# A change to a kernel

A Trainium2 kernel in raw Bass for eight cores. Each change is traced through the code before it is run; then its result is given, and at the end why.

## The inputs

From the reference program:

~~~python
D_MODEL = 1024
BATCH = 8
SEQ = 4096
DEPTH = 4
N_MIXERS = 2
ROPE_THETA = 10000.0
NORM_EPS = 1e-6
A_HEADS = 16
A_HEAD_DIM = 64
A_WIDTH = A_HEADS * A_HEAD_DIM
A_GROUPS = ((128, 1), (512, 4), (2048, 16))
A_N_GROUPS = len(A_GROUPS)
A_QKV_COLS = A_N_GROUPS * 3 * A_WIDTH
A_IN_COLS = A_QKV_COLS + A_WIDTH
B_HEADS = 16
B_KV_HEADS = 4
B_HEAD_DIM = 64
B_WIDTH = B_HEADS * B_HEAD_DIM
B_KV_WIDTH = B_KV_HEADS * B_HEAD_DIM
IDX_HEADS = 8
IDX_DIM = 64
TOPK_MAX = 256
Q_BLOCK = 128
B_SPLITS = (B_WIDTH, B_KV_WIDTH, B_KV_WIDTH, IDX_HEADS * IDX_DIM, IDX_DIM, IDX_HEADS, B_WIDTH)
B_IN_COLS = sum(B_SPLITS)
N_A_LAYERS = (DEPTH + 1) // 2
N_B_LAYERS = DEPTH // 2
def setup_inputs(seed: int = 0) -> dict:
    key = jax.random.key(seed)
    ks = jax.random.split(key, 12)
    f32 = jnp.float32
    x = jax.random.normal(ks[0], (BATCH, SEQ, D_MODEL), f32)
    c = jax.random.normal(ks[1], (BATCH, D_MODEL), f32)
    offset = jax.random.randint(ks[2], (BATCH, 1), 0, 4096, dtype=jnp.int32)
    positions = (offset + jnp.arange(SEQ, dtype=jnp.int32)[None, :]).astype(jnp.int32)
    norm_g = 1.0 + 0.02 * jax.random.normal(ks[3], (DEPTH, D_MODEL), f32)
    ada_w = 0.02 * jax.random.normal(ks[4], (DEPTH, D_MODEL, 3 * D_MODEL), f32)
    ada_b = 0.02 * jax.random.normal(ks[5], (DEPTH, 3 * D_MODEL), f32)
    a_w_in = jax.random.normal(ks[6], (N_A_LAYERS, D_MODEL, A_IN_COLS), f32) * (D_MODEL ** -0.5)
    a_w_out = jax.random.normal(ks[7], (N_A_LAYERS, A_WIDTH, D_MODEL), f32) * (A_WIDTH ** -0.5)
    b_w_in = jax.random.normal(ks[8], (N_B_LAYERS, D_MODEL, B_IN_COLS), f32) * (D_MODEL ** -0.5)
    b_w_out = jax.random.normal(ks[9], (N_B_LAYERS, B_WIDTH, D_MODEL), f32) * (B_WIDTH ** -0.5)
    final_g = 1.0 + 0.02 * jax.random.normal(ks[10], (D_MODEL,), f32)
    return {'x': x, 'c': c, 'positions': positions, 'norm_g': norm_g, 'ada_w': ada_w,
            'ada_b': ada_b, 'a_w_in': a_w_in, 'a_w_out': a_w_out, 'b_w_in': b_w_in,
            'b_w_out': b_w_out, 'final_g': final_g}
~~~

## The kernel

This version passes the check below. Parts that the changes do not touch are left out, as marked.

~~~python
import numpy as np
import ml_dtypes
import concourse.bass as bass
import concourse.mybir as mybir
from concourse.bass_utils import run_bass_kernel_spmd
from contextlib import ExitStack
F32 = mybir.dt.float32
BF16 = mybir.dt.bfloat16
I32 = mybir.dt.int32
U8 = mybir.dt.uint8
ALU = mybir.AluOpType
AF = mybir.ActivationFunctionType
AX = mybir.AxisListType.X
S = 4096
# ... lines 15 to 71 left out
    for hp in range(8):
# ... lines 73 to 114 left out
class Mem:
    def __init__(self, sb, off, end):
        self.sb, self.off, self.end = sb, off, end
    def get(self, n, dt):
        size = n * ESZ[dt]
        v = self.sb[:, self.off // 2:(self.off + size) // 2]
        self.off += (size + 255) // 256 * 256
        assert self.off <= self.end, (self.off, self.end)
        return v if dt == BF16 else v.bitcast(dt)
    def ring(self, count, n, dt):
        return [self.get(n, dt) for _ in range(count)]
class Waits:
    def __init__(self, e, sem, at):
        self.e, self.sem, self.at, self.seen = e, sem, at, {}
    def wait_ge(self, name, key):
        v = self.at[name][key]
        if self.seen.get(name, 0) < v:
            self.seen[name] = v
            self.e.wait_ge(self.sem[name], v)
# ... lines 134 to 145 left out
NRP = 3
COMPUTE = ("ci", "x", "sw", "v", "gt", "S", "P", "bS", "bP", "bex", "wi", "is", "o", "tr", "md",
           "qb", "ve", "ex", "th", "ndc", "sq", "sqr", "uta", "rl", "ca", "wtk", "tbs", "aca",
# ... lines 149 to 155 stand in the diff
def merged(a, b):
    ta, tb = sum(w for w, _ in a) or 1.0, sum(w for w, _ in b) or 1.0
    i = j = 0
    ca = cb = 0.0
    out = []
    while i < len(a) or j < len(b):
# ... lines 162 to 170 left out
class Prog:
# ... lines 172 to 174 left out
        self.at = {n: {} for n in COMPUTE + DMAS}
# ... lines 176 to 178 left out
    def mark(self, name, key, times=1):
        assert key not in self.at[name], (name, key)
        self.top[name] += times * (16 if name in DMAS else 1)
        self.at[name][key] = self.top[name]
        self.newest[name] = key
    def sg(self, name, key, times=1):
        by = 16 if name in DMAS else 1
        self.made[name] += by * times
        assert self.made[name] == self.at[name][key], (name, key, self.made[name], self.at[name][key])
        return self.sem[name], by
    def last(self, *names):
        return [(n, self.newest[n]) for n in names if n in self.newest]
    def build(self):
# ... lines 192 to 195 left out
        self.pos = dt("pos", [1, S], I32, kind="ExternalInput").ap()
# ... lines 197 to 201 left out
        self.awin = dt("awin", [2, 8, 10, 128, 8, 128], F32, kind="ExternalInput").ap()
# ... lines 203 to 207 left out
        self.out = dt("out", [S, D], F32, kind="ExternalOutput").ap()
        self.yTd = dt("yT_scr", [D, S], BF16, kind="Internal").ap()
        self.gbd = dt("gb_scr", [4, 128, D], F32, kind="Internal").ap()
        self.QTd = dt("QT_scr", [32, 128, 8, 128], BF16, kind="Internal").ap()
        self.QiTd = dt("QiT_scr", [8, 128, 4, 512], BF16, kind="Internal").ap()
        self.GTd = dt("GT_scr", [32, 64, 16, 128], BF16, kind="Internal").ap()
# ... lines 214 to 219 stand in the diff
            self.cb = es.enter_context(nc.sbuf_tensor("cbs", [128, CB_N], BF16))
            self.cf = es.enter_context(nc.sbuf_tensor("cfs", [128, CF_N], F32))
            self.sm = es.enter_context(nc.sbuf_tensor("small", [128, 512], F32))
# ... lines 223 to 227 left out
            self.sem = {n: es.enter_context(nc.semaphore(f"s_{n}")) for n in COMPUTE + DMAS if self.top[n]}
            block = es.enter_context(nc.Block())
            @block.tensor
            def _(e):
                self.tensor_program(e, Waits(e, self.sem, self.at))
            @block.scalar
            def _(e):
                self.scalar_program(e, Waits(e, self.sem, self.at))
            @block.vector
            def _(e):
                self.vector_program(e, Waits(e, self.sem, self.at))
            @block.gpsimd
            def _(e):
                self.gpsimd_program(e, Waits(e, self.sem, self.at))
            @block.sync
            def _(e):
                self.sync_program(e, Waits(e, self.sem, self.at))
# ... lines 245 to 247 left out
    def psb(self, bank, n=1):
        return self.ps[:, bank * 512:(bank + n) * 512]
    def lay_out(self):
        SB = self.SB
        self.UT = Mem(SB, UT_OFF, TAB_OFF).get(32768, BF16)
        self.UT3 = self.UT.rearrange("p (k t) -> p k t", k=8)
        self.TAB = Mem(SB, TAB_OFF, REG_OFF).get(8192, BF16)
        m = Mem(SB, REG_OFF, SIDE_OFF)
# ... lines 256 to 262 stand in the diff
        m = Mem(SB, SIDE_OFF, SIDE_END)
        self.b_yq = m.get(1024, BF16)
        self.b_dc = m.get(16, F32)
        m = Mem(SB, SIDE_END, REG_END)
        self.qb = m.ring(2, 512, BF16)
        m.get(1024, BF16)
        self.o_fg = Mem(SB, m.off, REG_END).get(1024, F32)
        self.t1 = m.ring(NRP, 512, F32)
# ... lines 271 to 282 left out
        q0, k0, v0 = m.get(4096, BF16), m.get(4096, BF16), m.get(4096, BF16)
        q1, k1, v1 = m.get(4096, BF16), m.get(4096, BF16), m.get(4096, BF16)
        self.a_QT, self.a_KT, self.a_V = [q0, q1], [k0, k1], [v0, v1]
        self.a_nd = m.get(8192, F32)
        self.a_PT = m.ring(3, 1024, BF16)
        self.a_yb = m.ring(2, 512, BF16)
# ... lines 289 to 314 left out
        self.b_qi = m.get(2048, BF16)
        self.b_rl = m.ring(3, 1024, F32)
        m = Mem(SB, TAB_OFF + 4 * K1, REG_OFF)
        self.b_junk0 = (m.get(4096, U8), m.get(4096, BF16))
        m = Mem(SB, REG_OFF, SIDE_OFF)
        self.b_junk1 = (m.get(4096, U8), m.get(4096, BF16))
    def plan_all(self):
# ... lines 322 to 328 stand in the diff
        self.xjoin = []
        self.join = []
# ... lines 331 to 347 left out
    def pp(self):
        self.npp += 1
        return (self.npp - 1) % 4
# ... lines 351 to 353 left out
    def piece(self, kind, ap):
        k = len(self.pieces)
        slot = sum(p["kind"] == "in" for p in self.pieces) % NWB
        self.pieces.append(dict(k=k, kind=kind, ap=ap, slot=slot, end=None))
        return k
    def place_pieces(self):
# ... lines 360 to 362 left out
        for i, st in enumerate(self.steps):
# ... lines 364 to 393 left out
        order = {"C": 0, "L": 1}
        for i, st in enumerate(self.steps):
# ... lines 396 to 411 left out
    def add(self, k, **kw):
        kw["k"] = k
        self.steps.append(kw)
        return kw
# ... lines 416 to 476 left out
        self.join = self.last("ld", "md", "xh", "sq", "tr", "uta", "utd", "gbs")
# ... lines 478 to 500 left out
    def st_x(self, l, piece, tc, dst):
# ... lines 502 to 504 left out
        st = dict(k="X", l=l, piece=piece, tc=tc, bank=b, free=list(self.bank[b]), i=i, tab=list(self.tab) + self.xjoin)
# ... lines 506 to 509 left out
        self.bank[b] = [("t2", i)]
        self.pieces[piece]["end"] = ("x", i)
        b2 = self.pp()
        nx = dict(k="R", i=i, tc=tc, dst=dst, bank=b2)
        return st, nx
    def st_r(self, nx):
# ... lines 516 to 521 left out
        if nx["dst"][0] == "ob":
            self.plan_ob(nx, 1)
        return nx
    def plan_ob(self, st, times):
        slot = self.nob % 2
        st["o"], st["oslot"], st["oprev"] = self.nob, slot, self.obn[slot]
        self.nob += 1
        self.mark(f"ob{slot}", st["o"], times)
# ... lines 530 to 536 stand in the diff
        def emit_proj(s):
            kind, u, tc = s
            hp, g = order[u]
            first = u < 2
            if kind == "V":
                if tc == 0:
                    s_piece[0] = self.piece("in", self.awin[la, hp, 3 * g + 2])
# ... lines 544 to 558 left out
            st = self.add("AX", l=l, u=u0 + u, g=g, tp=tp, half=half, j=j, piece=s_piece[0], kind=kind, bank=b[0],
                          free=list(self.bank[b[half]]), tab=self.tab + self.xjoin)
# ... lines 561 to 575 left out
            if tp == 3:
                pend.append(dict(k="AL", u=u0 + u, qk="QK".index(kind), last=[(f"xs{i % 3}", i) for i in (j - 2, j - 1, j)],
                                 join=self.join0 if first else []))
        def flush():
            while pend:
                st = pend.pop(0)
                if st["k"] == "AL":
                    self.mark(f"aq{st['u'] % 2}", (st["u"], st["qk"]), 4)
                self.steps.append(st)
# ... lines 585 to 591 stand in the diff
            d = DIL[g]
            nb = 32 // d
            U = u0 + u
            if kind == "S":
                self.add("S", l=l, u=U, s=j, g=g, free=list(self.bank[4] + self.bank[5]),
                         join=self.join0 if u == 0 else [])
# ... lines 598 to 602 left out
                if n >= 3:
                    self.aprev[U, j] = (u0 + (n - 3) // 16, min((n - 3) % 16 + 1, 15))
                self.bank[4] = [("ex", (U, j))]
                self.bank[5] = []
                return
            self.add("P", l=l, u=U, s=j, g=g, free=list(self.bank[6] + self.bank[7]))
# ... lines 609 to 638 stand in the diff
        def att_steps(u):
            out = []
            for s in range(17):
                if s < 16:
                    out.append((1.0, ("S", u, s)))
# ... lines 644 to 649 left out
        for u in range(24):
            nxt = proj_steps(u + 1) if u + 1 < 24 else self.wob_steps(l, [("S", (u0 + 22, 15))] + self.last("ad", "xs0", "xs1", "xs2"))
            for s in merged(att_steps(u), nxt):
                if s[0] in ("S", "P"):
                    emit_att(s)
                elif s[0] == "W":
# ... lines 656 to 664 stand in the diff
        return [(1.0, ("W", l, kc)) for kc in range(8)]
    def emit_w(self, s):
        _, l, kc = s
        w = self.awout if l % 2 == 0 else self.bwout
        p = self.piece("out", w[l // 2].rearrange("(k p) n -> p k n", p=128)[:, kc, :])
# ... lines 670 to 682 left out
    def plan_out(self, l, src, nxt, order, ahead=0):
# ... lines 684 to 688 left out
        for q in range(9):
            if q < 8:
                tc = order[q]
                for t4 in range(4):
# ... lines 693 to 698 left out
                    free = []
# ... lines 700 to 729 left out
        self.join = self.last("o", "tr", "ha", "sq", "xh", "uta", "utd", "wob", "hs0", "hs1", "hs2", "hs3", "hs4", "hs5", "hs6", "hs7")
# ... lines 731 to 734 left out
    def plan_b(self, l, src, last):
        lb = l // 2
        bw = self.bwin[lb]
        self.join0 = self.join
# ... lines 739 to 744 left out
        def rope(pc, dst):
            k = self.piece("in", bw[pc])
            for tc in range(8):
                st, nx = self.st_x(l, k, tc, dst)
# ... lines 749 to 766 left out
        self.bank[b] = [("wtk", l)]
        self.pieces[k]["end"] = ("wi", l)
        return self.plan_batt(l, bw, src, last)
    def plan_batt(self, l, bw, src, last):
# ... lines 771 to 792 left out
        def tick():
            clock[0] += 1
            while fin and fin[0][0] <= clock[0]:
                step_d(*fin.pop(0)[2])
# ... lines 797 to 846 left out
        def emit_bg(s):
# ... lines 848 to 852 left out
            elif kind == "I":
                _, n, t, c0, h = s
# ... lines 855 to 857 left out
                b, free = pair()
                key = (l, n, t, h, c0)
                self.add("I", l=l, n=n, t=t, h=h, c=c0, cw=cw, i=i, bank=b, free=free, rfree=relu[i % 3], key=key,
                         prev=ia_prev.get((t, c0)) if h else None,
# ... lines 862 to 910 left out
        def emit_s(i):
# ... lines 912 to 915 left out
            b, free = pair()
# ... lines 917 to 1004 left out
        order = list(range(7, -1, -1))
# ... lines 1006 to 1009 left out
        self.join = self.last("bS", "bP", "is", "bex", "rl", "ca", "aca", "ia", "u", "mk", "acd", "rc", "y6", "g5",
                              "d1", "d3", "yq", "ql0", "ql1", "qil")
# ... lines 1012 to 1014 left out
    def tensor_program(self, e, w):
        for st in self.steps:
# ... lines 1017 to 1024 left out
                self.pe_v(e, w, st)
            elif k == "S":
                self.pe_a_scores(e, w, st)
# ... lines 1028 to 1034 stand in the diff
                self.pe_transposes(e, w, st)
            elif k == "O":
                self.pe_out(e, w, st)
# ... lines 1038 to 1050 left out
        for name, key in events:
# ... lines 1052 to 1056 left out
    def pe_chunk(self, e, w, st, name, key, tc=None):
        tc = st["tc"] if tc is None else tc
        w3 = self.wbuf(st["piece"])
        w.wait_ge("cast", st["piece"])
        w.wait_ge("uta", (st["l"], tc, 5))
        w.wait_ge("utd", (st["l"], tc, 7))
        for name_, key_ in st["free"]:
            w.wait_ge(name_, key_)
        for kc in range(8):
            mm = e.matmul(self.psb(st["bank"]), lhsT=w3[:, kc, :], rhs=self.UT3[:, kc, tc * 512:(tc + 1) * 512],
                          start=(kc == 0), stop=(kc == 7))
        mm.then_inc(*self.sg(name, key))
# ... lines 1069 to 1071 left out
        bank = self.psb(st["bank"] + half)
# ... lines 1073 to 1076 left out
        for name, key in st["free"]:
# ... lines 1078 to 1088 left out
        for name, key in st["free"]:
            w.wait_ge(name, key)
        e.matmul(self.psb(st["bank"]), lhsT=self.cb[:, CB_SWAP:CB_SWAP + 128], rhs=self.qb[i % 2], start=True,
                 stop=True).then_inc(*self.sg("sw", i))
# ... lines 1093 to 1101 left out
        for name, key in st["free"]:
# ... lines 1103 to 1107 left out
                mm = e.matmul(self.psb(st["bank"])[:, jj * 128:(jj + 1) * 128],
                              lhsT=UTd[:, kc, r_, b_ * 128:(b_ + 1) * 128], rhs=w3[:, kc, :],
                              start=(kc == 0), stop=(kc == 7))
# ... lines 1111 to 1121 left out
        for name, key in st["free"]:
# ... lines 1123 to 1139 left out
        for name, key in st["free"]:
# ... lines 1141 to 1167 left out
        for name, key in st["free"]:
            w.wait_ge(name, key)
        for kc in range(8):
            mm = e.matmul(self.psb(st["bank"]), lhsT=cbc[:, kc, :], rhs=ws[:, kc, :], start=(kc == 0), stop=(kc == 7))
# ... lines 1172 to 1208 left out
        for name, key in st["free"]:
# ... lines 1210 to 1213 left out
                mm = e.matmul(self.psb(st["bank"])[:, jj * 128:(jj + 1) * 128],
                              lhsT=self.UT3[:, kc, J * 128:(J + 1) * 128], rhs=w3[:, kc, :],
                              start=(kc == 0), stop=(kc == 7))
# ... lines 1217 to 1220 left out
        for name, key in st["free"]:
# ... lines 1222 to 1224 left out
                mm = e.matmul(self.psb(st["bank"])[:, J * 8:(J + 1) * 8], lhsT=self.UT3[:, kc, J * 128:(J + 1) * 128],
                              rhs=w3[:, kc, 0:8], start=(kc == 0), stop=(kc == 7))
# ... lines 1227 to 1232 left out
        for name, key in st["free"]:
            w.wait_ge(name, key)
        for c1 in range(0, cw, 512):
            cn = min(512, cw - c1)
            mm = e.matmul(self.psb(st["bank"] + c1 // 512)[:, 0:cn], lhsT=Qi3[p0:p0 + 64, h // 2, t * 128:(t + 1) * 128],
                          rhs=self.b_Ki[p0:p0 + 64, c + c1:c + c1 + cn], start=True, stop=True)
# ... lines 1239 to 1244 left out
        for name, key in st["free"]:
            w.wait_ge(name, key)
        for e_ in range(2):
            e.matmul(self.psb(sl + e_), lhsT=self.b_KT[64 * e_:64 * e_ + 64, p * 4096 + j * 128:p * 4096 + (j + 1) * 128],
                     rhs=qb[64 * e_:64 * e_ + 64, p * 512:(p + 1) * 512], start=True, stop=False)
        for e_ in range(2):
# ... lines 1251 to 1253 left out
    def pe_b_pv(self, e, w, st):
# ... lines 1255 to 1257 left out
        w.wait_ge("ve", (st["l"], 1, 7))
        for name, key in st["free"]:
            w.wait_ge(name, key)
        for e_ in range(2):
# ... lines 1262 to 1264 left out
    def scalar_program(self, e, w):
        for st in self.steps:
            k = st["k"]
            if k == "consts":
                w.wait_ge("c0", 0)
                e.activation(out=self.sm[:, 384:392], in_=self.sm[:, 392:400], func=AF.Silu).then_inc(*self.sg("ci", 0))
            elif k == "tb":
                self.act_table(e, w, st)
            elif k == "X":
# ... lines 1274 to 1277 left out
                e.activation(out=self.qb[i % 2], in_=self.psb(st["bank"]), func=AF.Copy).then_inc(*self.sg("qb", i))
            elif k == "V":
# ... lines 1280 to 1282 left out
                if u >= 2:
                    w.wait_ge("P", (u - 2, 15))
                e.activation(out=self.a_V[u % 2][:, J0 * 128:(J0 + 4) * 128], in_=self.psb(st["bank"]),
# ... lines 1286 to 1298 stand in the diff
                self.act_norm(e, w, st)
            elif k == "N2":
                self.act_ut(e, w, st)
            elif k == "BV":
# ... lines 1303 to 1306 left out
                e.activation(out=self.b_V4[:, J0:J0 + 4, 2 * p:2 * p + 2, 0:64],
                             in_=self.psb(st["bank"]).rearrange("p (j e c) -> p j e c", j=4, e=2),
                             func=AF.Copy).then_inc(*self.sg("ve", (l, p, J0 // 4)))
            elif k == "WI":
                w.wait_ge("wi", st["l"])
                e.activation(out=self.wtok[:, :], in_=self.psb(st["bank"])[:, 0:256], func=AF.Copy,
                             scale=IDX_SCALE).then_inc(*self.sg("wtk", st["l"]))
            elif k == "BG":
                key = (st["l"], st["p"], st["tc"])
                w.wait_ge("gt", key)
# ... lines 1317 to 1341 left out
        which = st["which"]
# ... lines 1343 to 1345 left out
    def act_a_exp(self, e, w, st):
# ... lines 1347 to 1350 left out
        w.wait_ge("S", (u, s))
        if self.aprev.get((u, s)) is not None:
            w.wait_ge("P", self.aprev[u, s])
        P3 = self.a_PT[self.aslot[u, s]].rearrange("p (e q) -> p e q", e=2)
# ... lines 1355 to 1371 stand in the diff
        sm = self.sm
        self.wait_all(w, st.get("join", []))
        for i in range(4):
# ... lines 1375 to 1385 left out
            e.activation(out=self.norm_xh(tag, g, i), in_=self.norm_h(tag, g, i), func=AF.Square,
                         accum_out=sm[:, tt:tt + 1]).then_inc(*self.sg("sq", (tag, g, i)))
# ... lines 1388 to 1390 left out
    def act_ut(self, e, w, st):
        tag, g, l, tc = st["tag"], st["g"], st["l"], st["tc"]
        self.wait_all(w, st.get("join", []))
# ... lines 1394 to 1406 left out
        for name, key in st["rfree"]:
            w.wait_ge(name, key)
        e.activation(out=self.b_rl[i % 3][:, 0:cw], in_=self.psb(st["bank"], 2)[:, 0:cw],
                     func=AF.Relu).then_inc(*self.sg("rl", (l, i)))
# ... lines 1411 to 1426 left out
        l, n, it, t = st["l"], st["n"], st["it"], st["t"]
# ... lines 1428 to 1440 left out
    def vector_program(self, e, w):
        for st in self.steps:
# ... lines 1443 to 1451 left out
            elif k == "X":
                i = st["i"]
                c0 = st["tc"] * 512
                w.wait_ge("x", i)
                w.wait_ge("qb", i)
                if i >= NRP:
                    w.wait_ge("ad", i - NRP)
                self.wait_all(w, st["tab"])
                e.tensor_tensor(out=self.t2[i % NRP], in0=self.psb(st["bank"]), in1=self.TAB[:, c0:c0 + 512],
                                op=ALU.mult).then_inc(*self.sg("t2", i))
            elif k == "AX" and st["half"]:
                self.dve_rope(e, w, st)
            elif k == "R":
                i = st["i"]
                c0 = 4096 + st["tc"] * 512
                w.wait_ge("sw", i)
                if i >= NRP:
                    w.wait_ge("ad", i - NRP)
                e.tensor_tensor(out=self.t1[i % NRP], in0=self.psb(st["bank"]), in1=self.TAB[:, c0:c0 + 512],
                                op=ALU.mult).then_inc(*self.sg("t1", i))
            elif k == "S":
                self.dve_band(e, w, st)
            elif k == "E":
# ... lines 1475 to 1480 stand in the diff
                self.dve_residual(e, w, st)
            elif k == "N1":
# ... lines 1483 to 1499 left out
            elif k == "MK":
# ... lines 1501 to 1503 left out
                self.wait_all(w, st["prev"])
                e.tensor_scalar(out=self.b_mk[t][:, 0:ncols], in0=self.b_sc[t][:, 0:ncols],
                                scalar1=self.bs[:, 8 + t:9 + t], scalar2=NEG_BIG, op0=ALU.is_le,
                                op1=ALU.mult).then_inc(*self.sg("mk", (l, n, t)))
# ... lines 1508 to 1518 left out
    def dve_rope(self, e, w, st):
        j, tp = st["j"], st["tp"]
        po = self.psb(st["bank"], 2).rearrange("p (w i) -> p w i", w=2)
# ... lines 1522 to 1525 left out
        for name, ring, c0 in (("t2", self.a_tc, tp * 512), ("t1", self.a_ts, 2048 + tp * 512)):
# ... lines 1527 to 1541 left out
        which = st["which"]
# ... lines 1543 to 1584 left out
    def dve_mod(self, e, w, st):
        j, l, cc = st["j"], st["l"], st["cc"]
        pp = self.psb(st["bank"])
# ... lines 1588 to 1595 left out
        c0 = 192 + l * 24 + cc * 4
        w.wait_ge("ld", (j, "t"))
        e.tensor_reduce(out=self.sm[:, c0:c0 + 4], in_=tmp, axis=AX, op=ALU.add).then_inc(*self.sg("ld", (j, "r")))
        if cc >= 4:
            h0 = (cc - 4) * 512
            w.wait_ge("abb", l)
            n = self.layers.index(l)
            if cc == 4 and n:
                w.wait_ge("gbs", self.layers[n - 1])
            e.tensor_tensor(out=self.i_gbt[:, h0:h0 + 512], in0=pp, in1=self.i_abb[:, h0:h0 + 512],
                            op=ALU.add).then_inc(*self.sg("ld", (j, "g")))
    def dve_mod_end(self, e, w, st):
        l, sm = st["l"], self.sm
        m0 = 192 + l * 24
        w.wait_ge("c1", 0)
        w.wait_ge("c2", 0)
# ... lines 1612 to 1615 left out
        e.scalar_tensor_tensor(out=sm[:, 96 + l * 8:104 + l * 8], in0=sm[:, m0 + 8:m0 + 16], scalar=1.0,
                               in1=sm[:, 160 + l * 8:168 + l * 8], op0=ALU.add,
                               op1=ALU.mult).then_inc(*self.sg("ld", (l, "b")))
        e.tensor_copy(out=sm[:, 128 + l * 8:136 + l * 8],
                      in_=sm[:, m0:m0 + 8]).then_inc(*self.sg("ld", (l, "c")))
    def dve_band(self, e, w, st):
# ... lines 1622 to 1624 left out
        w.wait_ge("ex", (u, s))
        e.tensor_tensor(out=P3, in0=P3,
                        in1=self.cb[:, CB_BAND:CB_BAND + cols].unsqueeze(1).to_broadcast([128, 2, cols]),
                        op=ALU.mult).then_inc(*self.sg("bm", (u, s)))
    def dve_a_evict(self, e, w, st):
        u, G, g = st["u"], st["G"], st["g"]
# ... lines 1631 to 1662 stand in the diff
        w.wait_ge("gb", st["l"])
        w.wait_ge(f"wl{k % NST}", k)
        e.tensor_tensor(out=self.o_wob[:, kc * 1024:(kc + 1) * 1024], in0=self.wst[k % NST], in1=self.o_gb,
                        op=ALU.mult).then_inc(*self.sg("wob", k))
# ... lines 1667 to 1677 left out
    def dve_rstd(self, e, w, st):
        tag, g, sm = st["tag"], st["g"], self.sm
# ... lines 1680 to 1684 left out
        e.reciprocal(out=sm[:, 32 + 4 * g:36 + 4 * g], in_=ms).then_inc(*self.sg("nc", (tag, g, "r")))
    def dve_ut(self, e, w, st):
        tag, g, l, tc = st["tag"], st["g"], st["l"], st["tc"]
        self.wait_all(w, st.get("join", []))
# ... lines 1689 to 1738 left out
    def dve_bis_init(self, e, w, st):
# ... lines 1740 to 1742 left out
        cs = slice(t0, 4)
# ... lines 1744 to 1777 left out
        l, n, it, t = st["l"], st["n"], st["it"], st["t"]
# ... lines 1779 to 1786 left out
    def dve_update(self, e, w, st):
        l, n, it = st["l"], st["n"], st["it"]
        bs = self.bs
        st0, st1 = 32 + 4 * it, 36 + 4 * it
        if st["k"] == "UD":
            a, b, tag = 2 if n == 0 else 0, 2 if n == 7 else 3, "d"
            w.wait_ge("u", (l, n, "c", it, b - 1))
            e.scalar_tensor_tensor(out=bs[:, 20 + a:20 + b], in0=bs[:, 16 + a:16 + b], scalar=TOPK - 0.5,
                                   in1=bs[:, st0 + a:st0 + b], op0=ALU.is_gt,
                                   op1=ALU.mult).then_inc(*self.sg("u", (l, n, "ind", it, tag)))
# ... lines 1797 to 1811 left out
    def gpsimd_program(self, e, w):
        for st in self.steps:
# ... lines 1814 to 1816 left out
            elif k == "R":
                self.pool_rope(e, w, st)
# ... lines 1819 to 1829 stand in the diff
                e.memset(self.b_V, 1.0).then_inc(*self.sg("vms", st["l"]))
            elif k == "d5":
                w.wait_ge("d4r", st["key"])
                w.wait_ge("d4g", st["key"])
                e.tensor_tensor(out=self.b_rd[0:64, :], in0=self.b_rd[0:64, :], in1=self.b_gq[0:64, :],
                                op=ALU.mult).then_inc(*self.sg("g5", st["key"]))
    def pool_cast(self, e, w, st):
# ... lines 1837 to 1842 left out
        if p["prev"] is not None:
            w.wait_ge(*p["prev"])
        b = self.wgt if p["kind"] == "gate" else self.wbf[p["slot"]]
        e.tensor_copy(out=b, in_=self.wst[k % NST]).then_inc(*self.sg("cast", k))
    def pool_rope(self, e, w, st):
        i, tc, dst = st["i"], st["tc"], st["dst"]
        t1, t2 = self.t1[i % NRP], self.t2[i % NRP]
        w.wait_ge("t2", i)
        w.wait_ge("t1", i)
# ... lines 1852 to 1859 left out
        e.tensor_tensor(out=out, in0=t1, in1=t2, op=ALU.add).then_inc(*self.sg("ad", i))
# ... lines 1861 to 1870 left out
    def sync_program(self, e, w):
        for st in self.steps:
# ... lines 1873 to 1885 left out
            elif k == "tabst":
                w.wait_ge("tbs", "cos")
                e.dma_start(out=self.TABd[:, :], in_=self.TAB).then_inc(*self.sg("tabst", 0))
            elif k == "G":
                y, G = st["y"], st["G"]
                w.wait_ge("yb", y)
                e.dma_start(out=self.yTd[st["hp"] * 128:(st["hp"] + 1) * 128, G * 512:(G + 1) * 512],
                            in_=self.a_yb[y % 2]).then_inc(*self.sg(f"yo{y % 2}", y))
            elif k == "GB":
                l = st["l"]
                self.wait_all(w, st["join"])
                w.wait_ge("gbs", l)
                e.dma_start(out=self.o_gb, in_=self.gbd[l]).then_inc(*self.sg("gb", l))
            elif k == "FG":
                self.wait_all(w, st["join"])
                e.dma_start(out=self.o_fg, in_=self.fg.partition_broadcast(128)).then_inc(*self.sg("fg", st["l"]))
# ... lines 1902 to 1910 left out
            elif k == "F":
                for i in range(4):
                    l, n, tt = st["l"], 4 * st["g"] + i, 4 * st["tc"] + i
                    w.wait_ge("fin", n)
                    e.dma_start(out=self.out[tt * 128:(tt + 1) * 128, :],
# ... lines 1916 to 1921 stand in the diff
                self.dma_heads_load(e, w, st)
            elif k == "tabla":
# ... lines 1924 to 1928 left out
            elif k == "QI":
                self.wait_all(w, st["prev"])
                e.dma_start(out=self.b_qi, in_=self.QiTd[st["n"]].rearrange("p a q -> p (a q)")
                            ).then_inc(*self.sg("qil", (st["l"], st["n"])))
            elif k == "LQ":
                sq = st["sq"]
                self.wait_all(w, st["prev"])
# ... lines 1936 to 1939 left out
            elif k == "tabld":
                self.wait_all(w, st["join"])
                w.wait_ge("tabst", 0)
                e.dma_start(out=self.TAB, in_=self.TABd[:, :]).then_inc(*self.sg("tabld", st["l"]))
        for i in range(8):
            w.wait_ge(f"hs{i}", self.newest[f"hs{i}"])
    def dma_consts(self, e):
        e.dma_start(out=self.sm[:, 392:400], in_=self.cT[:, :]).then_inc(*self.sg("c0", 0))
        e.dma_start(out=self.cf[:, :], in_=self.cfd[:, :]).then_inc(*self.sg("k1", 0))
        e.dma_start(out=self.cb[:, :], in_=self.cbd[:, :]).then_inc(*self.sg("k0", 0))
        e.dma_start(out=self.sm[:, 288:384], in_=self.adabT[:, :]).then_inc(*self.sg("c1", 0))
# ... lines 1951 to 2002 left out
        _, which, a = st["dst"]
# ... lines 2004 to 2009 left out
    def dma_halves_store(self, e, w, st):
# ... lines 2011 to 2013 left out
        sem, by = self.sg(f"xs{j % 3}", j, 2)
        for s_ in range(2):
            w.wait_ge("ad", ("a", j, s_))
            e.dma_start(out=self.QKd[u % 2, st["qk"], s_, tp], in_=self.a_st[j % 3][:, 512 * s_:512 * s_ + 512]
                        ).then_inc(sem, by)
    def dma_heads_load(self, e, w, st):
# ... lines 2020 to 2022 left out
        self.wait_all(w, st["last"])
        if u >= 2:
            w.wait_ge("S", (u - 2, 15))
        sem, by = self.sg(f"aq{u % 2}", (u, qk), 4)
        for e_ in range(2):
            for s_ in range(2):
                p0 = 64 * e_ + 32 * s_
                e.dma_start(out=buf[p0:p0 + 32, :].rearrange("d (t c) -> d t c", t=8),
                            in_=self.QKd[u % 2, qk, s_].rearrange("p (t e d) c -> e d (p t) c", t=2, e=2)[e_]
                            ).then_inc(sem, by)
    def dma_table_a(self, e, w, st):
        self.wait_all(w, st["join"])
        w.wait_ge("tabst", 0)
        sem, by = self.sg("tabla", st["l"], 4)
        for t in range(2):
            for which in range(2):
# ... lines 2039 to 2044 stand in the diff
        sem, by = self.sg(f"ob{st['oslot']}", o, 2)
        for e_ in range(2):
            e.dma_start(out=self.GTd[4 * tc:4 * tc + 4, :, 2 * p + e_, :].rearrange("b d q -> d b q"),
                        in_=self.b_ob[st["oslot"]][64 * e_:64 * e_ + 64, :].rearrange("p (b q) -> p b q", b=4)
                        ).then_inc(sem, by)
# ... lines 2050 to 2114 left out
~~~

## The check

Each version is built for the chip and then run in the instruction-level simulator with its race detector on. The run must end, and the outputs must be finite and agree with the reference within bounds. A version can fail by a data race, a semaphore race, a deadlock, NaN or inf, wrong values, a read of memory that it has not written, or a refusal by the build. The simulator fills memory that was never written with NaN and refuses most reads of bytes that still belong to an earlier tile.

## Change 1, to the kernel above

~~~diff
--- before.py
+++ after.py
@@ -149,7 +149,7 @@
            "t2", "t1", "bm", "ev", "rcp", "nm", "wob", "ha", "nc", "xh", "utd", "ia", "u", "mk", "acd", "rc", "y6",
            "sg", "ld", "tb", "fin",
            "cast", "ad", "yb", "g5", "vms")
-DMAS = ("wl0", "wl1", "k0", "k1", "c0", "c1", "c2", "pos", "xs0", "xs1", "xs2", "aq0", "aq1", "tabla", "ad0", "ad1", "abb", "gbs", "tabst", "tabld",
+DMAS = ("wl0", "wl1", "k0", "k1", "c0", "c1", "c2", "pos", "xs0", "xs1", "xs2", "aq0", "aq1", "tabla", "n1", "n2", "n3", "n4", "ad0", "ad1", "abb", "gbs", "tabst", "tabld",
         "xl0", "xl1", "xl2", "xl3", "xl4", "xl5", "yo0", "yo1", "hl0", "hl1", "hl2", "hl3",
         "hs0", "hs1", "hs2", "hs3", "hs4", "hs5", "hs6", "hs7", "yl0", "yl1", "gb", "fg",
         "ob0", "ob1", "ql0", "ql1", "qil", "d1", "d2", "d3", "d4r", "d4g", "yq")
@@ -214,6 +214,8 @@
         self.TABd = dt("TAB_scr", [128, 8192], BF16, kind="Internal").ap()
         self.QKd = dt("QK_scr", [2, 2, 2, 4, 128, 512], BF16, kind="Internal").ap()
         self.dend = dt("den_scr", [32, 2048], F32, kind="Internal").ap()
+        self.adend = dt("aden_scr", [2, 4096], F32, kind="Internal").ap()
+        self.ardend = dt("arden_scr", [2, 4096], F32, kind="Internal").ap()
         self.rdend = dt("rden_scr", [32, 2048], F32, kind="Internal").ap()
         with ExitStack() as es:
             self.SB = es.enter_context(nc.sbuf_tensor("SB", [128, SB_BYTES // 2], BF16))
@@ -256,7 +258,7 @@
         self.wst = m.ring(NST, 1024, F32)
         self.wbf = m.ring(NWB, 1024, BF16)
         m = Mem(SB, SIDE_OFF, SIDE_END)
-        self.a_th, self.a_sg = m.get(512, F32), m.get(512, F32)
+        self.a_th = m.get(512, F32)
         m = Mem(SB, SIDE_OFF, SIDE_END)
         self.b_th = m.get(512, F32)
         self.b_ob = m.ring(2, 512, BF16)
@@ -322,7 +324,8 @@
         self.steps = []
         self.pieces = []
         self.bank = [[] for _ in range(8)]
-        self.nx = self.npp = self.nrope = self.nyo = self.nu = self.nob = 0
+        self.yb_at = {}
+        self.nh = self.nx = self.npp = self.nrope = self.nyo = self.nu = self.nob = 0
         self.obn = [None, None]
         self.hs_at = {}
         self.adlast, self.aslot, self.aprev, self.nm0, self.wob_last = {}, {}, {}, {}, {}
@@ -530,7 +533,7 @@
         self.obn[slot] = (f"ob{slot}", st["o"])
     def plan_a(self, l):
         la = l // 2
-        order = [(hp, g) for hp in range(8) for g in (2, 1, 0)]
+        order = [(hp, g) for hp in range(8) for g in (0, 1, 2)]
         u0 = self.nu
         self.nu += 24
         pend = []
@@ -585,7 +588,45 @@
         s_piece = [None]
         g_piece = [None]
         banks = []
+        nstep = [0]
+        h0 = self.nh
+        self.nh += 8
+        chain = []
         self.join0 = self.join
+        def step_n(k, h, u):
+            self.add("A" + k, l=l, h=h, u=u)
+            if k == "n1":
+                self.mark("n1", h, 2)
+            elif k == "n2":
+                self.mark("n2", h)
+            elif k == "n3":
+                self.mark("rcp", h)
+                self.mark("n3", h)
+            else:
+                for q in range(4):
+                    self.mark("n4", (h, q), 2)
+        def tick():
+            if chain:
+                step_n(*chain.pop(0))
+        def gate(hp, G):
+            if G == 0:
+                while chain:
+                    tick()
+                g_piece[0] = self.piece("gate", self.awin[la, hp, 9])
+            b = self.pp()
+            y = self.nyo
+            self.nyo += 1
+            h = h0 + hp
+            self.add("G", l=l, u=h, h=h, G=G, hp=hp, piece=g_piece[0], bank=b, free=list(self.bank[b]), y=y)
+            self.mark("gt", (h, G))
+            self.mark("th", (h, G))
+            self.mark("nm", (h, G, 0))
+            self.mark("nm", (h, G, 1))
+            self.mark("yb", y)
+            self.yb_at[h, G] = y
+            self.mark(f"yo{y % 2}", y)
+            self.bank[b] = [("nm", (h, G, 0))]
+            self.pieces[g_piece[0]]["end"] = ("gt", (h, G))
         def emit_att(s):
             kind, u, j = s
             hp, g = order[u]
@@ -609,30 +650,18 @@
             self.mark("P", (U, j))
             if j % 2 == 1:
                 G = j // 2
-                self.add("E", l=l, u=U, G=G, g=g, join=(self.join0 if u == 0 else []) + self.last("yb"))
+                prev = [("yb", self.yb_at[h0 + hp - 1, G])] if g == 0 and hp else []
+                self.add("E", l=l, u=U, G=G, g=g, join=(self.join0 if u == 0 else []) + prev)
                 self.mark("ev", (U, G))
                 self.bank[6] = [("ev", (U, G))]
                 self.bank[7] = []
-                if g == 2:
+                if g == 0:
                     self.mark("ndc", (U, G))
                     self.bank[7] = [("ndc", (U, G))]
-                if g == 0:
-                    if G == 0:
-                        g_piece[0] = self.piece("gate", self.awin[la, hp, 9])
-                    b = self.pp()
-                    y = self.nyo
-                    self.nyo += 1
-                    self.add("G", l=l, u=U, G=G, hp=hp, piece=g_piece[0], bank=b, free=list(self.bank[b]), y=y)
-                    self.mark("gt", (U, G))
-                    self.mark("th", (U, G))
-                    self.mark("rcp", (U, G))
-                    self.mark("nm", (U, G, 0))
-                    self.nm0[y] = (U, G, 0)
-                    self.mark("nm", (U, G, 1))
-                    self.mark("yb", y)
-                    self.mark(f"yo{y % 2}", y)
-                    self.bank[b] = [("nm", (U, G, 0))]
-                    self.pieces[g_piece[0]]["end"] = ("gt", (U, G))
+                if g == 2 and G == 7:
+                    chain.extend((k, h0 + hp, U) for k in ("n1", "n2", "n3", "n4"))
+            elif g == 0 and hp:
+                gate(hp - 1, j // 2)
         def proj_steps(u):
             return [(2.4, ("Q", u, t)) for t in range(8)] + [(2.4, ("K", u, t)) for t in range(8)] + \
                 [(2.2, ("V", u, t)) for t in range(8)]
@@ -656,9 +685,14 @@
                     self.emit_w(s)
                 else:
                     emit_proj(s)
+                nstep[0] += 1
+                if nstep[0] % 2 == 0:
+                    tick()
             flush()
+        for G in range(8):
+            gate(7, G)
         self.y_done = {tc: [(f"yo{y % 2}", y) for y in (self.nyo - 8 + tc, self.nyo - 9 + tc)] for tc in range(8)}
-        self.join = self.last("x", "S", "P", "gt", "ex", "ve", "th", "ndc", "bm", "ev", "nm", "ad", "yb", "yo0", "yo1", "xs0", "xs1", "xs2", "t1")
+        self.join = self.last("x", "S", "P", "gt", "ex", "ve", "n1", "n2", "n3", "n4", "rcp", "th", "ndc", "bm", "ev", "nm", "ad", "yb", "yo0", "yo1", "xs0", "xs1", "xs2", "t1")
         self.join_y = self.join
     def wob_steps(self, l, join):
         self.wob_join = join
@@ -1028,7 +1062,7 @@
             elif k == "P":
                 self.pe_a_pv(e, w, st)
             elif k == "G":
-                self.pe_chunk(e, w, st, "gt", (st["u"], st["G"]), tc=st["G"])
+                self.pe_chunk(e, w, st, "gt", (st["h"], st["G"]), tc=st["G"])
             elif k == "M":
                 self.pe_mod(e, w, st)
             elif k == "N2":
@@ -1286,13 +1320,13 @@
                              func=AF.Copy).then_inc(*self.sg("ve", (u, J0 // 4)))
             elif k == "S":
                 self.act_a_exp(e, w, st)
-            elif k == "E" and st["g"] == 2:
+            elif k == "E" and st["g"] == 0:
                 self.act_a_den(e, w, st)
             elif k == "G":
-                key = (st["u"], st["G"])
+                key = (st["h"], st["G"])
                 w.wait_ge("gt", key)
                 if st["y"] >= 1:
-                    w.wait_ge("nm", self.nm0[st["y"] - 1])
+                    w.wait_ge("yb", st["y"] - 1)
                 e.activation(out=self.a_th, in_=self.psb(st["bank"]), func=AF.Tanh,
                              scale=0.5).then_inc(*self.sg("th", key))
             elif k == "N1":
@@ -1355,17 +1389,11 @@
         sin = self.psb(4, 2).rearrange("p (e q) -> p e q", e=2)
         e.activation(out=P3[:, :, 0:cols], in_=sin[:, :, 0:cols], func=AF.Exp,
                      scale=0.125).then_inc(*self.sg("ex", (u, s)))
-    def nd_view(self, G, which):
-        nd2 = self.a_nd.rearrange("p (w t) -> p w t", w=2)
-        r0 = 2 * G
-        return nd2.rearrange("p w (i r) -> p w r i", r=16)[:, which, r0:r0 + 2, :]
     def act_a_den(self, e, w, st):
         u, G = st["u"], st["G"]
         self.wait_all(w, st["join"])
         w.wait_ge("P", (u, 2 * G + 1))
-        if G == 0 and (u - 1, 7, 1) in self.at["nm"]:
-            w.wait_ge("nm", (u - 1, 7, 1))
-        e.activation(out=self.nd_view(G, 1), in_=self.psb(7).rearrange("p (r i) -> p r i", r=2),
+        e.activation(out=self.a_nd[:, 4096 + G * 512:4096 + (G + 1) * 512], in_=self.psb(7),
                      func=AF.Copy).then_inc(*self.sg("ndc", (u, G)))
     def act_norm(self, e, w, st):
         tag, g = st["tag"], st["g"]
@@ -1475,6 +1503,9 @@
                 self.dve_a_evict(e, w, st)
             elif k == "G":
                 self.dve_a_gate(e, w, st)
+            elif k == "An3":
+                w.wait_ge("n2", st["h"])
+                e.reciprocal(out=self.a_dc(), in_=self.a_dc()).then_inc(*self.sg("rcp", st["h"]))
             elif k == "W":
                 self.dve_wob(e, w, st)
             elif k == "O":
@@ -1631,32 +1662,30 @@
         nd2 = self.a_nd.rearrange("p (w t) -> p w t", w=2)
         w.wait_ge("P", (u, 2 * G + 1))
         self.wait_own(w, "ev")
-        if g == 2:
+        if g == 0:
             self.wait_all(w, st["join"])
-            e.tensor_copy(out=self.nd_view(G, 0),
-                          in_=self.psb(6).rearrange("p (r i) -> p r i", r=2)).then_inc(*self.sg("ev", (u, G)))
+            e.tensor_copy(out=nd2[:, 0, G * 512:(G + 1) * 512], in_=self.psb(6)).then_inc(*self.sg("ev", (u, G)))
             return
-        po = self.psb(6, 2).rearrange("p (w i) -> p w i", w=2)
         if g == 1:
+            po = self.psb(6, 2).rearrange("p (w i) -> p w i", w=2)
             w.wait_ge("ndc", (u - 1, 7))
             r_, b0 = G // 2, (4 * G) % 8
             av = nd2.rearrange("p w (i r) -> p w r i", r=4)[:, :, r_, b0 * 128:b0 * 128 + 512]
         else:
-            av = nd2[:, :, G * 512:(G + 1) * 512]
+            po = self.psb(6, 2).rearrange("p (w r i) -> p w r i", w=2, r=2)
+            av = nd2.rearrange("p w (i r) -> p w r i", r=16)[:, :, 2 * G:2 * G + 2, :]
         e.tensor_tensor(out=av, in0=po, in1=av, op=ALU.add).then_inc(*self.sg("ev", (u, G)))
+    def a_dc(self):
+        return self.sm[:, 400:464]
     def dve_a_gate(self, e, w, st):
-        u, G = st["u"], st["G"]
+        h, G = st["h"], st["G"]
         nd2 = self.a_nd.rearrange("p (w t) -> p w t", w=2)
-        num, den = nd2[:, 0, G * 512:(G + 1) * 512], nd2[:, 1, G * 512:(G + 1) * 512]
-        w.wait_ge("ev", (u, G))
-        e.reciprocal(out=den, in_=den).then_inc(*self.sg("rcp", (u, G)))
-        w.wait_ge("th", (u, G))
-        if st["y"]:
-            w.wait_ge("yb", st["y"] - 1)
-        e.scalar_tensor_tensor(out=self.a_sg, in0=self.a_th, scalar=1.0, in1=self.psb(st["bank"]), op0=ALU.add,
-                               op1=ALU.mult).then_inc(*self.sg("nm", (u, G, 0)))
-        w.wait_ge("rcp", (u, G))
-        e.tensor_tensor(out=num, in0=num, in1=den, op=ALU.mult).then_inc(*self.sg("nm", (u, G, 1)))
+        num, rden = nd2[:, 0, G * 512:(G + 1) * 512], nd2[:, 1, G * 512:(G + 1) * 512]
+        w.wait_ge("th", (h, G))
+        e.scalar_tensor_tensor(out=self.a_th, in0=self.a_th, scalar=1.0, in1=self.psb(st["bank"]), op0=ALU.add,
+                               op1=ALU.mult).then_inc(*self.sg("nm", (h, G, 0)))
+        w.wait_ge("n4", (h, G // 2))
+        e.tensor_tensor(out=num, in0=num, in1=rden, op=ALU.mult).then_inc(*self.sg("nm", (h, G, 1)))
     def dve_wob(self, e, w, st):
         k, kc = st["piece"], st["kc"]
         self.wait_all(w, st["join"])
@@ -1819,11 +1848,11 @@
             elif k == "AX" and st["half"]:
                 self.pool_halves(e, w, st)
             elif k == "G":
-                u, G, y = st["u"], st["G"], st["y"]
-                w.wait_ge("nm", (u, G, 1))
+                h, G, y = st["h"], st["G"], st["y"]
+                w.wait_ge("nm", (h, G, 1))
                 if y >= 2:
                     w.wait_ge(f"yo{y % 2}", y - 2)
-                e.tensor_tensor(out=self.a_yb[y % 2], in0=self.a_nd[:, G * 512:(G + 1) * 512], in1=self.a_sg,
+                e.tensor_tensor(out=self.a_yb[y % 2], in0=self.a_nd[:, G * 512:(G + 1) * 512], in1=self.a_th,
                                 op=ALU.mult).then_inc(*self.sg("yb", y))
             elif k == "vms":
                 self.wait_all(w, st["join"])
@@ -1916,6 +1945,8 @@
                                 in_=self.o_n[n % 8]).then_inc(*self.sg(f"hs{n % 8}", (l, n)))
             elif k == "R" and st["dst"][0] == "ob":
                 self.dma_rope_store(e, w, st)
+            elif k in ("An1", "An2", "An3", "An4"):
+                self.dma_a_den(e, w, st)
             elif k == "AS":
                 self.dma_halves_store(e, w, st)
             elif k == "AL":
@@ -2039,6 +2070,28 @@
                 e.dma_start(out=self.a_tab[64 * t:64 * t + 64, which * 2048:which * 2048 + 2048].rearrange("p (a c) -> p a c", a=4),
                             in_=self.TABd[64 * t:64 * t + 64, which * 4096:which * 4096 + 4096].rearrange(
                                 "p (a t c) -> t p a c", a=4, t=2)[t]).then_inc(sem, by)
+    def dma_a_den(self, e, w, st):
+        h, k = st["h"], st["k"]
+        den = self.a_nd[:, 4096:8192]
+        if k == "An1":
+            w.wait_ge("ev", (st["u"], 7))
+            sem, by = self.sg("n1", h, 2)
+            for e_ in range(2):
+                e.dma_start(out=self.adend[e_:e_ + 1, :], in_=den[64 * e_:64 * e_ + 1, :]).then_inc(sem, by)
+        elif k == "An2":
+            w.wait_ge("n1", h)
+            e.dma_start(out=self.a_dc(), in_=self.adend.rearrange("e (p i) -> (e p) i", i=64)).then_inc(*self.sg("n2", h))
+        elif k == "An3":
+            w.wait_ge("rcp", h)
+            e.dma_start(out=self.ardend.rearrange("e (p i) -> (e p) i", i=64), in_=self.a_dc()).then_inc(*self.sg("n3", h))
+        else:
+            w.wait_ge("n3", h)
+            for q in range(4):
+                sem, by = self.sg("n4", (h, q), 2)
+                cs = slice(q * 1024, (q + 1) * 1024)
+                for e_ in range(2):
+                    e.dma_start(out=den[64 * e_:64 * e_ + 64, cs],
+                                in_=self.ardend[e_:e_ + 1, cs].partition_broadcast(64)).then_inc(sem, by)
     def dma_gate_store(self, e, w, st):
         o, p, tc = st["o"], st["p"], st["tc"]
         w.wait_ge("sg", (st["l"], p, tc))
~~~

### Trace

1. The diff, hunk by hunk:
 - `DMAS`: new semaphores n1, n2, n3, n4.
 - `build`: DRAM scratch `adend` and `ardend`, [2,4096] F32 each.
 - `lay_out`: `a_sg` (512 F32) removed; `a_th` stays.
 - `plan_all`: `yb_at` and `nh` added.
 - `plan_a`: group order becomes (0,1,2); a chain of An1..An4 steps per head; gates delayed into the next head's g=0 unit, with head 7's after the loop.
 - `emit_att`: E copies for g=0 and adds for g=1,2; E's join becomes a per-G yb.
 - PE, ACT and Pool G steps are keyed by head; ACT th waits on yb.
 - `act_a_den` and `dve_a_evict`: new views of `a_nd`, banks 6 and 7.
 - `dve_a_gate` and An3: reciprocal on `sm[:,400:464]`.
 - `dma_a_den`: DMAs on the sync queue.

2. Evict views. For g=0, G=0, DVE copies bank 6 to num columns 0..511 and ACT copies bank 7 to `a_nd` columns 4096..4607. For g=2, G=7, `po` is [128,2,2,256] and `av` takes r=14..15 of an (i r) split with r=16, so i=256 and the shapes agree. Is an operand with three free dims legal for `tensor_tensor`? The VectorE scalar-operand page of the Trainium skill names this layout as three 3-D patterns, and the SBUF page takes the partition from dim 0 with later dims as element steps, so w, r, i fit. Both PSUM dims belong to one tensor input and the other input is in SBUF.

3. Order among groups. The g=1 unit waits `"ndc", (u - 1, 7)`, and unit u-1 is now the g=0 unit of the same head. `wait_own(w, "ev")` orders each add after the earlier evicts. g=2 follows on the same queue. ndc is marked only for g=0, matching the ACT branch `st["g"] == 0`. Closed.

4. Reuse of num and den by the next head. For head 1, G=0: P with j=0 is even, so `gate(hp - 1, j // 2)` runs gate(0,0); P with j=1 then emits E with `prev = [("yb", self.yb_at[h0 + hp - 1, G])]`. The key exists by then. At j=14 the gate is (0,7), and j=15 uses it. Both ACT and DVE take this join for g=0. Pool's yb waits nm(h,G,1), which reads den, so both halves are finished before they are overwritten.

5. Single `a_th`. ACT writes th, DVE overwrites it in place in nm(h,G,0), and Pool reads it for yb. The next th waits `w.wait_ge("yb", st["y"] - 1)`. The old use of `a_sg` is covered by that same wait. The DVE gate loses its waits on ev, rcp and the previous yb: ev comes through n4, n3, rcp, n2, n1, and n1 waits `("ev", (u, 7))`; yb comes through th.

6. Scratch reuse between heads. An1 of head h writes `adend`; the read by An2 of h-1 was complete before rcp(h-1), which sync waited for in An3. An2 of h writes `a_dc`; the An3 store of h-1 read it, and sync's An4 waited n3(h-1). An3 of h writes `ardend`, which the n4 DMAs of h-1 read; it waits rcp(h), behind the DVE gates of h-1 that waited n4(h-1,3), the full total. Closed for reuse. Other uses of columns 400..463 in `sm`, if any, sit in lines left out.

7. Chain placement. For unit 2 (g=2), G=7 extends the chain with four steps; `tick()` runs every second step, and gate(0,0) empties the rest before its own step. Sync waits n1, rcp, n3 in that order, and DVE's An3 waits n2, issued earlier in step order. No later step feeds an earlier one. For head 7 the loop `for G in range(8): gate(7, G)` starts by emptying the chain. No cycle shows.

8. n1, n2, n3 counts. n1: two DMAs, mark 2, value 32 per head, waited only at the total. n2 and n3: one DMA each, 16 per head. Head 1's n1 DMAs start after sync waited n1(0), rcp(0) (which DVE raises behind its wait on n2(0)) and n3(0), so no two heads overlap on these semaphores.

9. n4 counts. The plan marks `self.mark("n4", (h, q), 2)` for q=0..3, giving for head 0 the values 32, 64, 96, 128. Sync issues, after one `w.wait_ge("n3", h)`, eight DMAs:
 `for q in range(4): sem, by = self.sg("n4", (h, q), 2)` and, within it, two `dma_start` with `.then_inc(sem, by)`.
 No wait stands between them, so all eight are in flight on one semaphore. DVE waits `w.wait_ge("n4", (h, G // 2))`: for G=0 the wait is n4 ≥ 32, for G=2 it is ≥ 64, for G=6 it is ≥ 128.

10. Does n4 ≥ 32 mean that the two q=0 DMAs have landed? That would need completion in issue order. The DMA page of the Trainium skill says the contrary: each DMA's 16 is made up of separate engine completions, HWDGE completion is not FIFO per issuing engine, and two DMAs in flight on one semaphore can fill each other's count. The value 32 can come from q=1's pair, or from a mix. Then `e.tensor_tensor(out=num, in0=num, in1=rden, ...)` may read den columns 0..511 while q=0 is still writing them. Only the wait for 128, at q=3, is met by one set of increments alone.

11. Does another line close it? The waits before the gate are th and nm(h,G,0), neither tied to n4. The chain may finish emission well before gate G=0, but that is time, not order. Elsewhere the printed kernel separates the slots in flight by semaphore: yo{y%2}, hs{n%8}, xs{j%3}, ob{slot}. aq{u%2} carries two keys, and the lines that wait on it are left out. The n4 fault stays open, and it recurs for every head, from head 0 of the first A layer.

12. Remaining places. `y_done` for head 7 uses the last eight y in G order, as before. `rcp` has one key per head and one increment. The new DMA operands run from DRAM to SBUF or back; n4's destination has 64 partitions at 0 or 64. `partition_broadcast(64)` on a [1,1024] slice depends on that method's handling of the leading 1, which the printed lines do not show.

13. Weighing. Data views, reuse and queue order hold. The fault is four partial waits on one semaphore with eight unordered DMAs behind it. The ambiguity is present on any schedule that leaves those DMAs in flight together, and the race over den is its consequence. The forecast is a semaphore race at the wait n4 ≥ 32 of head 0; a data race on den is the second candidate.

Verdict before the run: it fails with a semaphore race (chance of passing: 12 in 100).

### Result

The version failed with a semaphore race.

~~~text
SemaphoreRace: DVE (I-84144) waits for semaphore $170 s_n4 >= 32, which can be met by SP (I-105106) (incremented it to 16), SP (I-105107) (incremented it to 32) and also by SP (I-105111) (incremented it to 96), SP (I-105112) (incremented it to 112): on hardware the wait may pass after either.
~~~

## Trying a fix

Steps 9 and 10 found this: DVE's s_n4 >= 32 is head 0's q=0 wait. I-105106 and I-105107 are the q=0 pair; I-105111 (to 96) is q=2's second DMA, I-105112 (to 112) q=3's first. Waiting for key (h, 3) counts all eight.

~~~diff
--- before.py
+++ after.py
@@ -1685,5 +1685,5 @@
         e.scalar_tensor_tensor(out=self.a_th, in0=self.a_th, scalar=1.0, in1=self.psb(st["bank"]), op0=ALU.add,
                                op1=ALU.mult).then_inc(*self.sg("nm", (h, G, 0)))
-        w.wait_ge("n4", (h, G // 2))
+        w.wait_ge("n4", (h, 3))
         e.tensor_tensor(out=num, in0=num, in1=rden, op=ALU.mult).then_inc(*self.sg("nm", (h, G, 1)))
     def dve_wob(self, e, w, st):
~~~

Key (h, 3) is 128 per head, which only all eight DMAs supply. The next head's n4 increments follow SP's wait on rcp, which DVE raises after the earlier gates' waits, so they cannot race. No count or space changes, and SP's eight DMAs need nothing from these gates, so no cycle arises. The main risk is a second fault in later heads or in the move to the output projection, partly left out. Chance of passing: 77 in 100.

The patched version passed the check.

The run confirms that waiting for all eight DMAs clears the reported race; the patched version was not run on a chip. The patch cures the fault but adds more order than needed: the multiplies of G=0 to 5 now also wait for the later quarters, so the change's wait by quarter is given up. The planned totals for q=0 to 2 remain as marks for which the gate no longer waits.

## Why change 1 failed

The rule comes from the DMA page of the Trainium skill: completion is not FIFO per issuing engine, so a partial total on a shared semaphore does not say which DMA has landed. When a wait counts DMA increments, an increment that it does not count is safe only when it is ordered after that wait, or after the increments that the wait counted.

Before the change no DMA stood here: DVE took the reciprocal of `den` in SBUF behind its wait on `"ev", (u, G)`, and multiplied behind its wait on `"rcp", (u, G)`.

A chip would be exposed too: the page reports stale data on trn2 from two DMAs in flight on one semaphore, and here the multiply could read `den` before the reciprocals landed. Not run on a chip.

The trace in hindsight. The forecast of the trace was right, and steps 9 and 10 decided it. Recounted: two DMAs of 16 per quarter give 32, and four quarters give 128 per head; n1 is 32 and n2 and n3 are 16 per head.

Step 11 misreads the waits before the multiply: `dve_a_gate` raises nm(h,G,0) and does not wait on it, and from G=1 on th is tied to n4, through the previous gate's yb and nm(h,G-1,1). That tie reaches only the count which the previous gate waited for, so it closes nothing and the conclusion stands. Step 13's four partial waits are three, since the wait at 128 is for the total, as step 10 says.

Step 6 left other uses of `sm` columns 400 to 463 to unseen lines, step 11 left the waits on aq open, and step 12 left the shape from `partition_broadcast(64)` open. The patched version keeps these lines, so its pass settles them for the check only. The den race named second is the same fault's consequence, and the patched version does not have it.

To carry over. When a change splits one wait into partial waits on a DMA semaphore, check that every increment beyond the awaited value is ordered after the wait or after the increments it counts; if one is not, wait for the total or give each awaited part its own semaphore.
